# A change to a kernel

A Trainium2 kernel in Tile for eight cores. Each change is traced through the code before it is run; then its result is given, and at the end why.

## The inputs

From the reference program:

~~~python
D_MODEL = 1024
BATCH = 1
SEQ = 512
DEPTH = 2
DEC_BATCH = 1
DEC_SEQ = 512
PAST_LEN = 128
N_MIXERS = 2
EXPAND = 2
D_INNER = EXPAND * D_MODEL
N_HEADS = 8
DA_HEAD_DIM = D_INNER // (2 * N_HEADS)
DA_V_DIM = 2 * DA_HEAD_DIM
DA_QK_WIDTH = 2 * N_HEADS * DA_HEAD_DIM
DA_IN = 2 * DA_QK_WIDTH + 2 * D_INNER
ROPE_THETA = 10000.0
Q_BLOCK = 128
RET_QK_DIM = D_MODEL // N_HEADS
RET_V_DIM = D_INNER // N_HEADS
RET_QK_WIDTH = N_HEADS * RET_QK_DIM
RET_IN = 2 * RET_QK_WIDTH + 2 * D_INNER
RET_CHUNK = 128
RET_ROT_BASE = 10000.0
N_ATTN_LAYERS = (DEPTH + 1) // 2
N_RET_LAYERS = DEPTH // 2
NORM_EPS = 1e-6
SUBLN_EPS = 1e-5
kernel_name = "diffattn_retnet_bidir_encoder"
_drawn_inputs = setup_float32
def setup_float32(seed: int = 0) -> dict:
    key = jax.random.key(0)
    ks = jax.random.split(key, 16)
    f32 = jnp.float32
    base_decay = jnp.log(-jnp.log1p(-(2.0 ** (-5.0 - jnp.arange(N_HEADS, dtype=f32)))))
    return {
        "x_prompt": jax.random.normal(ks[0], (BATCH, SEQ, D_MODEL), f32),
        "x_sample": jax.random.normal(ks[1], (DEC_BATCH, DEC_SEQ, D_MODEL), f32),
        "norm_g": 1.0 + 0.02 * jax.random.normal(ks[2], (DEPTH, D_MODEL), f32),
        "da_w_in": jax.random.normal(ks[3], (N_ATTN_LAYERS, D_MODEL, DA_IN), f32) * D_MODEL ** -0.5,
        "da_lambda_q1": 0.1 * jax.random.normal(ks[4], (N_ATTN_LAYERS, DA_HEAD_DIM), f32),
        "da_lambda_k1": 0.1 * jax.random.normal(ks[5], (N_ATTN_LAYERS, DA_HEAD_DIM), f32),
        "da_lambda_q2": 0.1 * jax.random.normal(ks[6], (N_ATTN_LAYERS, DA_HEAD_DIM), f32),
        "da_lambda_k2": 0.1 * jax.random.normal(ks[7], (N_ATTN_LAYERS, DA_HEAD_DIM), f32),
        "da_subln_g": 1.0 + 0.02 * jax.random.normal(ks[8], (N_ATTN_LAYERS, DA_V_DIM), f32),
        "da_w_out": jax.random.normal(ks[9], (N_ATTN_LAYERS, D_INNER, D_MODEL), f32) * D_INNER ** -0.5,
        "ret_w_in": jax.random.normal(ks[10], (N_RET_LAYERS, D_MODEL, RET_IN), f32) * D_MODEL ** -0.5,
        "ret_decay_fwd": base_decay[None] + 0.1 * jax.random.normal(ks[11], (N_RET_LAYERS, N_HEADS), f32),
        "ret_decay_bwd": base_decay[None] + 0.1 * jax.random.normal(ks[12], (N_RET_LAYERS, N_HEADS), f32),
        "ret_subln_g": 1.0 + 0.02 * jax.random.normal(ks[13], (N_RET_LAYERS, RET_V_DIM), f32),
        "ret_w_out": jax.random.normal(ks[14], (N_RET_LAYERS, D_INNER, D_MODEL), f32) * D_INNER ** -0.5,
        "final_norm_g": 1.0 + 0.02 * jax.random.normal(ks[15], (D_MODEL,), f32),
    }
def setup_float32(seed=0):
    import zlib
    import numpy as np
    out = dict(_drawn_inputs(seed))
    spreads = {}
    factors = {'da_lambda_q1': 6.61, 'da_subln_g': 5.263, 'ret_subln_g': 5.626, 'final_norm_g': 2.862}
    for name, (base, spread) in spreads.items():
        noise = np.random.default_rng([zlib.crc32(name.encode()), seed]).standard_normal(out[name].shape)
        drawn = base * np.exp(spread * noise) if base else spread * noise
        out[name] = __import__('jax').numpy.asarray(drawn.astype(out[name].dtype))
    for name, factor in factors.items():
        out[name] = (out[name] * factor).astype(out[name].dtype)
    return out
def setup_inputs():
    return {k: jnp.asarray(v).astype(jnp.bfloat16) for k, v in setup_float32(0).items()}
~~~

## The kernel

This version passes the check below. Parts that the changes do not touch are left out, as marked.

~~~python
import math
import numpy as np
import ml_dtypes
import concourse.bass as bass
from concourse import mybir
from concourse.libnrt import TRN2_NUM_CORES_PER_NODE, CoreAddress, get_dma_mask_from_physical, logical_to_physical_core_id
BF = mybir.dt.bfloat16
F32 = mybir.dt.float32
AF = mybir.ActivationFunctionType
ALU = mybir.AluOpType
AX = mybir.AxisListType
GROUPS = [list(range(8))]
# ... lines 13 to 16 left out
NA = 5
LAMBDA_INIT = 0.8 - 0.6 * math.exp(-0.3 * 0)
def input_shard_spec():
    return {}
def _tables():
    pos = np.arange(S, dtype=np.float32)
    inv0 = (10000.0 ** (-np.arange(0, HD, 2, dtype=np.float32) / HD)).astype(np.float32)
    inv1 = (1.0 / (10000.0 ** np.linspace(0.0, 1.0, HD // 2, dtype=np.float32))).astype(np.float32)
    out = []
    for inv in (inv0, inv1):
        ang = inv[:, None] * pos[None, :]
        c, s = np.cos(ang), np.sin(ang)
        out.append(np.concatenate([c, c], 0))
# ... lines 30 to 59 stand in the diff
        self.bufs, self.tasks, self.release, self.bias = bufs, {}, {}, 0.0
    def add(self, name, eng, dur, fn, deps=(), acq=(), rel=(), at=0.0, prio=0.0, use=()):
        assert name not in self.tasks, name
        self.tasks[name] = (fn, list(deps))
    def emit(self):
        names, done = list(self.tasks), set()
        assert sorted(ORDER) == list(range(len(names)))
        for i in ORDER:
            fn, deps = self.tasks[names[i]]
            assert done.issuperset(deps), names[i]
            fn()
            done.add(names[i])
def kernel(tc, ins, outs):
    nc = tc.nc
    from contextlib import ExitStack
    with ExitStack() as ctx:
# ... lines 76 to 84 left out
        hTa = wts.tile([128, NA, 512], BF, name="hTa", tag="w2vg")
        hTb = wts.tile([128, 8 - NA, 512], BF, name="hTb", tag="w2qk")
# ... lines 87 to 90 left out
        def load_x(eng, i):
            eng.dma_start(out=xt[:, i, :], in_=ins["x_prompt"][0, i * 128:(i + 1) * 128, :])
        nc.scalar.dma_start(out=grow[:], in_=ins["norm_g"][:, :].rearrange("l (kt p) -> (l kt) p", p=128))
# ... lines 94 to 102 left out
        def load_w1(i):
            return nc.sync.dma_start(
                out=w1[:, :, i * 256:(i + 1) * 256],
                in_=ins["da_w_in"][0, :, bass.ds(pid * 256 + i * 2048, 256)].rearrange("(kt p) c -> p kt c", p=128),
# ... lines 107 to 109 left out
        for hf in range(2):
            for g in range(2):
                nc.sync.dma_start(
                    out=xs[1][hf * 64 + g * 32:hf * 64 + g * 32 + 32, :],
                    in_=ins["x_sample"][0, bass.ds(pid * 32 + g * 256, 32), hf * 512:(hf + 1) * 512])
# ... lines 115 to 123 left out
        wo1 = wts.tile([128, 16, 1024], BF, name="wo1")
        gf = const.tile([128, 512], BF, name="gf")
        gf4 = const.tile([128, 256], BF, name="gf4")
        nc.sync.dma_start(out=tab[:, 0:2, :], in_=tab_d[:, 0:2, :])
        load_w1(2)
        load_w1(3)
        for i, n in enumerate(("da_lambda_q1", "da_lambda_k1", "da_lambda_q2", "da_lambda_k2")):
            nc.sync.dma_start(out=lq[:, i, :], in_=ins[n][0, :].partition_broadcast(128))
        for l, n in enumerate(("da_subln_g", "ret_subln_g")):
            nc.sync.dma_start(out=sgT[:, l, :], in_=ins[n][0, :].rearrange("(ft p) -> p ft", p=128))
# ... lines 134 to 143 stand in the diff
                    mybir.DependencyClass.Sync, mybir.DependencyReason.DATA), reason="after the exchange")
        def loads_a(trigger):
# ... lines 146 to 152 stand in the diff
                )
            W["w2qk"] = wts.tile([128, 8, 256], BF, name="w2qk", tag="w2qk")
            W["w2vg"] = wts.tile([128, 8, 512], BF, name="w2vg", tag="w2vg")
            for (w, o, base, mul, n) in (("w2qk", 0, 0, 128, 128), ("w2qk", 128, 1024, 128, 128),
                                         ("w2vg", 0, 2048, 256, 256), ("w2vg", 256, 4096, 256, 256)):
                nc.sync.dma_start(
                    out=W[w][:, :, o:o + n],
                    in_=ins["ret_w_in"][0, :, bass.ds(pid * mul + base, n)].rearrange("(kt p) c -> p kt c", p=128),
                )
            nc.sync.dma_start(out=tab[:, 2:4, :], in_=tab_d[:, 2:4, :])
            for hf in range(2):
                nc.sync.dma_start(out=gf[hf * 64:(hf + 1) * 64, :],
                                  in_=ins["final_norm_g"][hf * 512:(hf + 1) * 512].partition_broadcast(64))
            for q in range(4):
                nc.sync.dma_start(out=gf4[q * 32:(q + 1) * 32, :],
                                  in_=ins["final_norm_g"][q * 256:(q + 1) * 256].partition_broadcast(32))
        def loads_b(trigger, part):
            if part == 0:
                W["wo2"] = wts.tile([128, 16, 1024], BF, name="wo2", tag="wo2")
            ds = [nc.sync.dma_start(
                out=W["wo2"][:, c * 2:(c + 1) * 2, :],
                in_=ins["ret_w_out"][0, c * 256:(c + 1) * 256, :].rearrange("(kt p) n -> p kt n", p=128))
                for c in range(part * 4, part * 4 + 4)]
            after(ds[:1], trigger)
        P = Plan(dict(s=4, mm=2, t=2, pre=4, rt1=2, rt2=2, e=2, a=2, og=4, th=2, xn=2))
# ... lines 178 to 183 left out
        gT = const.tile([128, 2, 8], BF, name="gT")
        gT32 = const.tile([128, 8], F32, name="gT32")
        nlam = const.tile([128, 1], F32, name="nlam")
        sg = const.tile([128, 2, 2], F32, name="sg")
        dtab = const.tile([128, 896], BF, name="dtab")
        w2p = wts.tile([128, 8, 2, 2, 64], BF, name="w2p")
        st = [dict() for _ in range(2)]
        ROPE_ENG = ("DVE", "POOL")
        G = {}
        def t_slot():
            return ps.tile([128, 512], BF, name="tp", tag="t", bufs=2)[:]
        def send_slot(l, s, qb, ft):
            if s == 0:
# ... lines 197 to 199 left out
                return G[n][:, 2 * qb:2 * qb + 2, ft, :]
            g, r = qb // 2, qb % 2 * 4
# ... lines 202 to 218 left out
        P.add("warm", "PE", 2.6, f, at=0.4, acq=[("s", "z")], rel=["z"], prio=90)
        def f():
            gp = t_slot()[:, 0:16]
            nc.tensor.transpose(gp, grow[:], ident[0:16, 0:16])
            G["gp"] = gp
        P.add("gp", "PE", 0.1, f, at=2.6, acq=[("t", "gp")], prio=60)
        def f():
            nc.vector.tensor_copy(gT[:].rearrange("p l k -> p (l k)"), G["gp"])
        P.add("gT", "DVE", 0.08, f, ["gp"])
        def f():
            nc.vector.tensor_copy(gT32[:], G["gp"][:, 0:8])
        P.add("gT32", "DVE", 0.08, f, ["gp"], rel=["gp"])
# ... lines 231 to 238 left out
        P.add("lam0", "DVE", 0.9, f, at=18.0)
# ... lines 240 to 247 left out
        P.add("lam", "DVE", 0.13, f, ["lam1"])
        for i in range(2):
            for two in range(2):
# ... lines 251 to 254 left out
                P.add(f"w2p{i}{two}", "POOL", 0.55, f, ["got_w2qk"])
# ... lines 256 to 260 left out
        P.add("iota", "POOL", 0.85, f, at=4.0, prio=-50)
        def f():
            dexp = const.tile([128, 2], F32, name="dexp")
            nc.scalar.activation(dexp[:], dec[:], AF.Exp)
            G["dexp"] = dexp
        P.add("dexp", "ACT", 0.1, f, at=18.0)
        def f():
            dneg = const.tile([128, 1], F32, name="dneg")
            nc.vector.tensor_scalar(dneg[:], G["dexp"][:, 0:1], -1.0, None, ALU.mult)
            nc.vector.tensor_scalar(dp, it, 0.0, dneg[:], ALU.max, ALU.mult)
        P.add("dp0", "DVE", 0.7, f, ["dexp", "iota"], at=24.0)
        def f():
            nc.vector.tensor_scalar(it, it, 0.0, G["dexp"][:, 1:2], ALU.min, ALU.mult)
# ... lines 274 to 280 stand in the diff
            nc.scalar.activation(dtab[:], dp, AF.Exp, bias=kbias[:])
        P.add("dtab", "ACT", 1.0, f, ["dp2"])
        def none():
            pass
        def loading(name, dep, durs, at=0.0):
            prev = [dep] if dep else []
# ... lines 287 to 292 stand in the diff
                prev = [n]
        last = []
        def to_rank0(cc, sem, buf, rows):
            for arm in tc.SwitchCoreId([mybir.EngineType.Pool], n=TRN2_NUM_CORES_PER_NODE):
                rank = arm.logical % 8
                phys = [logical_to_physical_core_id(arm.logical - rank + r, arm.node_id_4) for r in range(8)]
                masks = [None] + [get_dma_mask_from_physical(phys[r], phys[0]) for r in range(1, 8)]
                if rank:
                    to = CoreAddress.from_physical(phys[0])
                    cc.remote_dma(rows(rank), rows(0), remote_sem=sem, pid=to.pnc, routing_id=to.rid,
                                  dma_engine_mask=masks[rank])
                else:
                    cc.wait_inc(sem, sum(bin(m).count("1") for m in masks[1:]), acquire=[buf])
        def exchange(group, stream, open_deps, parts):
# ... lines 307 to 310 left out
            P.add(f"{group}_open", "POOL", 0.1, f, list(open_deps) + last)
            P.add(f"{group}_rdy", "NET", 0.05, none, [f"{group}_open"])
            P.add(f"{group}_rdx", "X", 0.8, none, [f"{group}_rdy"])
            for i, p in enumerate(parts):
                def f(i=i, p=p):
# ... lines 316 to 319 left out
                    inc = sum(cc.remote_dma_broadcast_einops(dst, src, remote_sem=cc.sems[i], **p["how"])
# ... lines 321 to 325 left out
                P.add(f"{k}_send", "POOL", 0.15, f, list(p["deps"]) + [f"{group}_rdx"])
# ... lines 327 to 330 left out
            P.add(f"{group}_close", "POOL", 0.01, f, [p["name"] + "_send" for p in parts])
# ... lines 332 to 336 left out
        for i in range(4):
            at = (4.2, 3.4, 5.0, 5.6)[i]
            for part, lo, hi, tag in (("a", 0, NA, "s"), ("b", NA, 8, "mm")):
                def f(i=i, part=part, lo=lo, hi=hi, tag=tag):
                    tp = ps.tile([128, hi - lo, 128], BF, name="xtp", tag=tag, bufs=P.bufs[tag])
                    for k in range(lo, hi):
                        nc.tensor.transpose(tp[:, k - lo, :], xt[:, i, k * 128:(k + 1) * 128], ident[:])
                    G[f"xtp{part}{i}"] = tp
                P.add(f"xT{part}{i}", "PE", 0.1 * (hi - lo), f, at=at, acq=[(tag, f"xtp{part}{i}")], prio=20 - i)
            for lo, hi in ((0, NA),) if i < 3 else ((0, 3), (3, NA)):
# ... lines 347 to 359 stand in the diff
                sq = wk.tile([128, 1024], BF, name=f"dsq{i}", tag="e")
                if i < 3:
                    nc.scalar.activation(sq[:], xt[:, i, :], AF.Square, accum_out=acc)
                else:
                    nc.vector.scalar_tensor_tensor(sq[:], xt[:, i, :], 1.0, xt[:, i, :], ALU.mult, ALU.mult,
                                                   accum_out=acc)
            P.add(f"xss{i}", "ACT" if i < 3 else "DVE", 1.1, f, [], at=at, prio=-20)
        def f():
            nc.vector.tensor_scalar(xms[:], dss[:], 1.0 / 1024, NORM_EPS, ALU.mult, ALU.add)
        P.add("xms", "DVE", 0.07, f, [f"xss{i}" for i in range(4)])
        def f():
            rsqrt(xr[:, 0, :], xms[:])
        P.add("xpow", "POOL", 1.0, f, ["xms"])
# ... lines 373 to 375 left out
        P.add("xr23", "DVE", 0.14, f, ["xpow"])
        def f():
            nc.vector.tensor_scalar(xr[:, 1, :], xr[:, 0, :], 0.5, None, ALU.mult)
        P.add("xr1", "DVE", 0.07, f, ["xpow"])
# ... lines 380 to 383 left out
        P.add("diag", "DVE", 0.8, f, ["xpow"])
# ... lines 385 to 389 left out
        P.add("rb", "PE", 1.0, f, ["diag"], acq=[("s", "rb")])
        def f():
            nc.vector.tensor_tensor(tabr[:], tab[:, 0:2, :], G["rb"][:].unsqueeze(1).to_broadcast([128, 2, 512]), ALU.mult)
        P.add("tabr", "DVE", 1.15, f, ["rb"], rel=["rb"], at=10.5)
        def hk(l, s, k):
            if l == 0 and s == 0:
                return hTa[:, k, :] if k < NA else hTb[:, k - NA, :]
            return st[s]["hT"][:, k, :]
        def rstd_tasks(k, src, deps, at=0.0, pm=0, width=512, use=()):
            def f():
                sq = wk.tile([128, width], BF, name=f"sq{width}")
                G["ss" + k] = wk.tile([128, 1], F32, name="ss")
                nc.scalar.activation(sq[:], src(), AF.Square, accum_out=G["ss" + k][:])
            P.add("ss" + k, "ACT", 0.1 + width / 930, f, deps, at=at, use=use)
            def f():
# ... lines 405 to 411 stand in the diff
            P.add("ms" + k, "DVE", 0.07, f, ["mp" + k], rel=["mp" + k])
            def f():
                G["r" + k] = wk.tile([128, 1], F32, name="rstd")
                rsqrt(G["r" + k][:], G["ms" + k][:])
            P.add("r" + k, "POOL", 0.5, f, ["ms" + k])
        def gather(l, s, src, deps, open_deps, follow=None, at=0.0):
            k = f"{l}{s}"
            rstd_tasks(k, src, deps, at)
            def f():
# ... lines 421 to 427 stand in the diff
                    nc.tensor.transpose(tp[:, j].rearrange("p a b -> p (a b)"), G["xn" + k][:, j * 128:(j + 1) * 128],
                                        ident[:])
                G["tp" + k] = tp
            P.add("tp" + k, "PE", 0.35, f, ["xn" + k], acq=[("t", "tp" + k)], rel=["xn" + k])
            def f():
                hs = act.tile([128, 2, 4, 64], BF, name=f"hs{k}", tag=f"hs{s}")
                G["hs" + k] = hs
                for hf in range(2):
                    nc.vector.tensor_tensor(
                        hs[:, hf], G["tp" + k][:, :, hf, :],
                        gT[:, l, hf * 4:(hf + 1) * 4].unsqueeze(2).to_broadcast([128, 4, 64]), ALU.mult)
            P.add("hs" + k, "DVE", 0.7, f, ["tp" + k, "gT"], rel=["tp" + k])
            def dst():
                st[s]["hT"] = act.tile([128, 8, 512], BF, name=f"hT{k}", tag=f"hT{s}")
                return st[s]["hT"][:]
            def src2():
                h = G["hs" + k][:].rearrange("p a b c -> p (a b) c")
                if s == 0:
                    return [(st[s]["hT"][:].rearrange("p k (r t) -> p k r t", r=8), h)]
                return [(st[s]["hT"][:, :, g * 256:(g + 1) * 256].rearrange("p k (r t) -> p k r t", r=8),
                         h[:, :, g * 32:(g + 1) * 32]) for g in range(2)]
            exchange("g_ag" + k, f"s{s}", open_deps, [dict(
                name="ag" + k, wire=2.91, dst=dst, src=src2, how=dict(repeat="R p k t -> S p k R t"),
                deps=["hs" + k], follow=follow)])
        def proj_tasks(name, steps, make, deps, dur, at=0.0, chunk=4, more=None, prio=0):
            n = len(steps)
            for c in range(0, n, chunk):
# ... lines 455 to 459 left out
                d = list(deps) if c == 0 else [f"{name}.{c - chunk}"]
                d += more[c] if more else []
                P.add(f"{name}.{c}" if c + chunk < n else name, "PE", dur * chunk, f, d,
                      acq=[("mm", name)] if c == 0 else [], at=at, prio=prio)
        def mm_tile():
            return ps.tile([128, 512], F32, name="mm", tag="mm", bufs=2)
        def head_proj(n, l, s, lhs, deps, at=0.0):
            if n == "qk000":
                ks = [5, 0, 1, 2, 6, 3, 4, 7]
                more = [["xb3.5"], ["xa3.0"], [], [], ["xb3.6"], ["xa3"], [], ["xb3"]]
                deps = [d for d in deps if d not in ("xa3", "xb3")]
            else:
                ks, more = range(8), None
            proj_tasks(n, [(lambda: G[n][:], lambda k=k: lhs(k), lambda k=k: hk(l, s, k), j == 0, j == 7)
                           for j, k in enumerate(ks)], mm_tile, deps, 0.262, at, chunk=1 if more else 4, more=more, prio=200 if more else 0)
        def token_proj(n, l, s, j, w, c0, deps, at=0.0):
            proj_tasks(n, [(lambda i=i: G[n][:, i % 2 * 256:i % 2 * 256 + 256],
                            lambda i=i, k=k: hk(l, s, k)[:, i * 128:(i + 1) * 128],
                            lambda k=k: w()[:, k, c0:c0 + 256], k == 0, k == 7)
                           for i in (2 * j, 2 * j + 1) for k in range(8)], mm_tile, deps, 0.131, at, chunk=8)
        def vg(l, s, j, w, cv, cg, deps, at=0.0):
# ... lines 481 to 484 left out
            token_proj("vp" + k, l, s, j, w, cv, deps, at)
            token_proj("gp" + k, l, s, j, w, cg, deps, at)
# ... lines 487 to 495 left out
            P.add("v" + k, "ACT", 0.72 if raw else 0.5, f, ["vp" + k] + xd, rel=["vp" + k])
            def f():
                th = wk.tile([128, 2, 256], BF, name="th")
                G["th" + k] = th
                p = G["gp" + k][:].rearrange("p (a b) -> p a b", a=2)
                if raw:
                    for i in range(2):
                        nc.scalar.activation(th[:, i, :], p[:, i, :], AF.Tanh, scale=xr[:, 1, 2 * j + i:2 * j + i + 1])
                else:
                    nc.scalar.activation(th[:], p, AF.Tanh, scale=0.5)
            P.add("th" + k, "ACT", 0.72 if raw else 0.5, f, ["gp" + k] + xd, acq=[("th", "th" + k)], use=["gp" + k])
            def f():
                if "g" + str(l) not in st[s]:
                    st[s]["g" + str(l)] = act.tile([128, 4, 256], BF, name=f"g{l}{s}", tag=f"g{s}")
# ... lines 510 to 516 stand in the diff
                (nc.gpsimd if eng == "POOL" else nc.vector).tensor_tensor(
                    G["rt1" + k][:], G["pre" + k][:], get_tab()[:, t0, :], ALU.mult)
            P.add("rt1" + k, eng, 1.05 if eng == "POOL" else 0.34, f, deps, acq=[("rt1", "rt1" + k)], rel=["pre" + k])
            def f():
                t2 = wk.tile([128, 512], BF, name="rt2")
                G["rt2" + k] = t2
                for a, b in ((0, 64), (64, 0)):
                    nc.vector.tensor_tensor(t2[a:a + 64], G["pre" + k][b:b + 64], get_tab()[b:b + 64, t0 + 1, :], ALU.mult)
            P.add("rt2" + k, "DVE", 0.68, f, deps, acq=[("rt2", "rt2" + k)], rel=["pre" + k])
            def f():
                nc.vector.tensor_tensor(dst(), G["rt1" + k][:], G["rt2" + k][:], ALU.add)
            P.add(fin, "DVE", 0.34, f, ["rt1" + k, "rt2" + k], rel=["rt1" + k, "rt2" + k])
        def gate_tasks(l, s, qb, eps, root, extra):
            k = f"{l}{s}{qb}"
            def f():
                sq = wk.tile([128, 256], BF, name="osq")
                G["oss" + k] = wk.tile([128, 1], F32, name="oss", bufs=4)
                nc.scalar.activation(sq[:], G["o" + k], AF.Square, scale=root(), accum_out=G["oss" + k][:])
            P.add("oss" + k, "ACT", 0.45, f, ["o" + k] + extra, use=["o" + k])
            def f():
                G["or" + k] = wk.tile([128, 1], F32, name="orstd", bufs=4)
# ... lines 538 to 549 stand in the diff
                    nc.tensor.transpose(tp[:, ft, :], G["og" + k][:, ft * 128:(ft + 1) * 128], ident[:])
                G["otp" + k] = tp
            P.add("otp" + k, "PE", 0.16, f, ["og" + k], acq=[("t", "otp" + k)], rel=["og" + k])
            def f():
                for ft in range(2):
                    nc.scalar.activation(send_slot(l, s, qb, ft), G["otp" + k][:, ft, :].rearrange(
                        "p (a b) -> p a b", a=2 if s == 0 else 4), AF.Copy, scale=sg[:, l, ft:ft + 1])
            P.add("oT" + k, "ACT", 0.5, f, ["otp" + k, "lam0"], rel=["otp" + k])
        def o_tile():
            return o_slot()
        def av(l, s, qb, deps):
            k = f"{l}{s}{qb}"
            def f():
                G["o" + k] = o_tile()
# ... lines 564 to 570 stand in the diff
            def dst():
                G[f"oR{l}{s}{x}"] = act.tile([128, 8, 2 * n], BF, name=f"oR{l}{s}{x}", tag=f"oR{s}{x}")
                return G[f"oR{l}{s}{x}"][:]
            def src():
                return [(G[f"oR{l}{s}{x}"][:], G[f"oT{l}{s}{x}"][:].rearrange("p s a b -> p s (a b)"))]
            qbs = range(4) if g is None else (2 * g, 2 * g + 1)
            return dict(name=f"a2a{l}{s}{x}", wire=0.73 if g is None else 0.36, dst=dst, src=src,
                        how=dict(rearrange="R P S F -> S P R F"), deps=[f"oT{l}{s}{qb}" for qb in qbs], follow=follow)
        def a2a(l, s, open_deps, follow=None):
            exchange(f"g_a2a{l}{s}", f"s{s}", open_deps, [a2a_part(l, s, follow)])
        def outproj(l, s, wo, at=0.0, g=None, res=None, tag="mm"):
# ... lines 582 to 586 left out
            def add(name, f, d, deps, first):
                P.add(name, "PE", d, f, deps, acq=[(tag, "y" + k)] if first else [], at=at)
# ... lines 589 to 596 left out
            if res:
                add(f"yr{k}", f, 2 * dur, [f"xlo{s}", f"a2a{k}_send"], True)
            for p in range(4):
                def f(p=p):
# ... lines 601 to 603 left out
                    for kt in range(p * 4, p * 4 + 4):
                        for q in range(Q):
                            nc.tensor.matmul(G["y" + k][q * n:(q + 1) * n, :], oR[:, kt // 2, kt % 2 * n:kt % 2 * n + n],
                                             wo()[:, kt, q * C:(q + 1) * C], start=(kt == 0 and not res), stop=(kt == 15))
                add(f"y{k}" if p == 3 else f"y{k}.{p}", f, 4 * dur,
                    [f"a2a{k}", "ld_wo1" if l == 0 else "ld_wo2"] + ([f"yr{k}"] if res else []) if p == 0 else [f"y{k}.{p - 1}"], p == 0 and not res)
        def residual(s, xres):
            k = f"0{s}"
            def f():
                xn = act.tile([128, 512], F32, name=f"x{k}n")
                nc.vector.tensor_tensor(xn[:], G["y" + k][:], xres(), ALU.add)
                G["x" + k] = xn
            P.add("x" + k, "DVE", 0.66, f, ["y" + k], rel=["y" + k])
# ... lines 617 to 621 left out
            P.add(f"xhi{s}", "POOL", 0.6, f, ["xn1" + str(s)])
# ... lines 623 to 625 left out
            P.add(f"xlo{s}", "POOL", 1.1, f, [f"xhi{s}"])
        def layer0(s, deps):
            for h in range(2):
                for i in range(2):
# ... lines 630 to 632 left out
                    head_proj(n, 0, s, lambda kt, c0=c0: w1[:, kt, c0:c0 + 128], deps, at=8.9 if i else 7.0)
# ... lines 634 to 636 left out
                    P.add("e" + n, "ACT", 0.5, f, [n], rel=[n], acq=[("pre", "pre" + k)])
# ... lines 638 to 643 left out
            for j in range(2):
                vg(0, s, j, lambda: w1, 512, 768, deps, at=13.5)
            for qb in range(4):
                k = f"0{s}{qb}"
                for h in range(2):
                    def f(qb=qb, h=h, k=k):
                        G[f"sc{k}{h}"] = ps.tile([128, 512], F32, name="sc", tag="s", bufs=4)
                        nc.tensor.matmul(G[f"sc{k}{h}"][:], st[s]["q"][:, h, qb * 128:(qb + 1) * 128],
                                         st[s]["k"][:, h, :], start=True, stop=True)
                    P.add(f"sc{k}{h}", "PE", 0.262, f, [f"rope{s}0{h}", f"rope{s}1{h}"], acq=[("s", f"sc{k}{h}")])
                    def f(qb=qb, h=h, k=k):
# ... lines 655 to 659 left out
                    P.add(f"nm{k}{h}", "DVE", 0.6, f, [f"sc{k}{h}"] + ([f"nm{k}0"] if h else []),
                          acq=[("e", "e" + k)] if h == 0 else [], use=[f"sc{k}{h}"])
                    def f(qb=qb, h=h, k=k):
                        nc.scalar.activation(G["e" + k][:, h, :], G[f"sc{k}{h}"][:], AF.Exp,
                                             bias=G["nm" + k][:, h:h + 1], accum_out=G["sm" + k][:, h:h + 1])
                    P.add(f"ex{k}{h}", "ACT", 0.66, f, [f"nm{k}{h}"], rel=[f"sc{k}{h}"])
                def f(qb=qb, k=k):
                    e, sm = G["e" + k], G["sm" + k]
                    c2 = wk.tile([128, 2], F32, name="c2")
                    nc.vector.reciprocal(c2[:, 0:1], sm[:, 1:2])
                    nc.vector.tensor_scalar(c2[:, 1:2], c2[:, 0:1], sm[:, 0:1], nlam[:], ALU.mult, ALU.mult)
                    e2 = wk.tile([128, 512], BF, name="e2")
                    nc.vector.tensor_scalar(e2[:], e[:, 1, :], c2[:, 1:2], None, ALU.mult)
# ... lines 673 to 686 stand in the diff
                        nc.tensor.transpose(tp[:, kb, :], G["a" + k][:, kb * 128:(kb + 1) * 128], ident[:])
                    G["atp" + k] = tp
                P.add("atp" + k, "PE", 0.32, f, ["mix" + k], acq=[("t", "atp" + k)], rel=["a" + k])
                def f(qb=qb, k=k):
                    if qb == 0:
                        st[s]["aT0"] = act.tile([128, 4, 512], BF, name=f"aT{s}", tag=f"aT{s}")
                    nc.scalar.copy(st[s]["aT0"][:, :, qb * 128:(qb + 1) * 128], G["atp" + k])
                P.add("aT" + k, "ACT", 0.5, f, ["atp" + k] + ([f"aT0{s}0"] if qb else []), rel=["atp" + k])
                av(0, s, qb, ["aT" + k])
                gate_tasks(0, s, qb, lambda k=k: G["es" + k][:],
                           lambda qb=qb: xr[:, 2, qb:qb + 1] if s == 0 else 1.0 / 16, ["es" + k])
        def layer1(s):
            deps = [f"ag1{s}"]
            for i in range(2):
                k = f"{s}2{i}"
                n = "rq" + k
                head_proj(n, 1, s, lambda kt, i=i: w2p[:, kt, i, :, :].rearrange("p a b -> p (a b)"), deps + W2P)
# ... lines 704 to 706 left out
                P.add("e" + n, "ACT", 0.5, f, [n], rel=[n], acq=[("pre", "pre" + k)])
# ... lines 708 to 711 left out
                rope(k, dst, 2, "DVE", lambda: tab, ["e" + n], "rope" + k)
            for j in range(2):
                vg(1, s, j, lambda: W["w2vg"], 0, 256, deps + ["ld_w2vg"])
            for kb in range(4):
                k = f"1{s}{kb}"
                def f(kb=kb, k=k):
                    r = st[s]["r"]
                    G["rsc" + k] = ps.tile([128, 512], F32, name="rsc", tag="s", bufs=4)
                    nc.tensor.matmul(G["rsc" + k][:], r[:, 1, kb * 128:(kb + 1) * 128], r[:, 0, :], start=True, stop=True)
                P.add("rsc" + k, "PE", 0.262, f, [f"rope{s}20", f"rope{s}21"], acq=[("s", "rsc" + k)])
                def f(kb=kb, k=k):
                    if kb == 0:
# ... lines 724 to 730 stand in the diff
        def wts_ya():
            return w1[:].rearrange("p a b -> p (a b)")
        def final(s, g=None):
            x = "" if g is None else str(g)
            n = 64 if g is None else 32
            k, Q = f"1{s}{x}", 128 // n
            C = 1024 // Q
            if g is None:
                def f():
                    G["x" + k] = act.tile([128, 512], F32, name=f"x{k}n", tag="x01n")
                    nc.vector.tensor_tensor(G["x" + k][:], G["y" + k][:], G[f"x0{s}"][:], ALU.add)
                P.add("x" + k, "DVE", 0.66, f, ["y" + k, "xlo1"], rel=["y" + k])
# ... lines 743 to 750 left out
            P.add("yb" + k, "DVE", 0.05 + C / 840, f, ["rf" + k], rel=["y" + k] if g is not None else [])
            def dst():
                return wts_ya()[:, (s * 2 + (g or 0)) * 2048:(s * 2 + (g or 0)) * 2048 + 8 * C]
            def f():
                for q in range(Q):
                    eng = nc.scalar if q % 2 and g == 1 else nc.sync
                    rows = outs[s][0, :, :] if g is None else outs[s][0, g * 256:(g + 1) * 256, :]
                    eng.dma_start(out=rows[:, q * C:(q + 1) * C].rearrange("(r t) c -> t r c", r=8),
                                  in_=G["ya" + k][q * n:(q + 1) * n, :, :])
            P.add("store" + k, "X", 2.0, f, ["fin" + k])
            P.add("stored" + k, "NET", 3.2 if g is None else 1.7, none, ["store" + k])
            P.add("end" + k, "X", 2.0, none, ["stored" + k])
# ... lines 763 to 776 stand in the diff
        gather(0, 1, lambda: xs[1][:], [], [], loads_a, at=12.5)
        P.bias = B1
        layer0(1, ["ag01"])
        P.bias = B0
# ... lines 781 to 789 stand in the diff
        P.bias = B0
        layer1(0)
        P.bias = B1
        layer1(1)
        P.bias = B0
        a2a(1, 0, ["v101"])
        outproj(1, 0, lambda: W["wo2"], tag="s")
        ends = [final(0)]
        P.bias = B1
        for g in range(2):
            outproj(1, 1, lambda: W["wo2"], g=g, res=(lambda: G["xhi1"], lambda: G["xlo1"]), tag="s")
            ends.append(final(1, g))
        exchange("g_tail", "s1", [f"{x}0{t}{j}" for x in ("vp", "gp") for t in range(2) for j in range(2)], [a2a_part(1, 1, g=0), a2a_part(1, 1, g=1)] + ends)
        P.emit()
~~~

## The check

Each version is built for the chip and then run in the instruction-level simulator with its race detector on. The run must end, and the outputs must be finite and agree with the reference within bounds. A version can fail by a data race, a semaphore race, a deadlock, NaN or inf, wrong values, a read of memory that it has not written, or a refusal by the build. The simulator fills memory that was never written with NaN and refuses most reads of bytes that still belong to an earlier tile. Tile gives a tile its slot at its first write; tiles of one tag take their slots in the order in which the code first writes them, while other ready work may be reordered; a deadlock over slots is found when the kernel is built. The race detector takes semaphore waits and drains, with what follows from them, as order. Queue order serves between TensorE's matmuls and transposes, except in the row-tile case below; on another engine it does not order a compute instruction's write after an earlier compute instruction's read, whatever the distance. It also counts as data races, when nothing orders them, two engines on one PSUM bank and 32-partition quadrant, reads included; two matmuls from different row tiles of one tiling mode into one bank and quadrant; and two Pool instructions in which different Q7 cores both read or both write the same 16 partitions, the cores being counted from each operand's start partition. A wait on an engine's compute instruction covers its earlier compute instructions. Most reads of SBUF or PSUM bytes last written under another tensor's name are refused, padding included.

## Change 1, to the kernel above

~~~diff
--- before.py
+++ after.py
@@ -30,30 +30,29 @@
         out.append(np.concatenate([s, -s], 0))
     return np.stack(out, 1).astype(ml_dtypes.bfloat16)
 ORDER = [
-    191, 192, 0, 193, 1, 2, 3, 23, 26, 22, 11, 17, 24, 25, 18, 27, 19, 20, 28, 32, 29, 30, 33, 34, 36, 37, 35, 76,
-    31, 39, 77, 78, 79, 80, 38, 81, 21, 82, 83, 88, 84, 40, 41, 89, 44, 100, 90, 42, 43, 45, 184, 185, 94, 186, 46,
-    187, 101, 188, 47, 92, 189, 102, 91, 95, 190, 48, 93, 113, 194, 96, 86, 197, 51, 12, 98, 106, 195, 4, 114, 85,
-    5, 97, 107, 87, 117, 99, 103, 152, 104, 300, 49, 110, 120, 196, 168, 153, 136, 198, 105, 154, 121, 52, 50, 199,
-    6, 122, 13, 123, 200, 155, 53, 124, 108, 301, 54, 302, 201, 156, 125, 109, 202, 157, 126, 55, 115, 111, 158,
-    128, 116, 129, 56, 112, 160, 118, 159, 127, 203, 204, 169, 161, 57, 137, 205, 170, 119, 138, 162, 14, 58, 206,
-    139, 163, 171, 15, 140, 130, 208, 210, 141, 59, 172, 131, 216, 164, 142, 173, 132, 60, 62, 217, 16, 165, 207,
-    133, 144, 143, 174, 218, 134, 211, 61, 145, 9, 135, 209, 219, 176, 175, 220, 212, 146, 177, 63, 268, 213, 214,
-    236, 147, 178, 269, 64, 148, 166, 222, 179, 221, 65, 215, 167, 7, 149, 270, 229, 180, 237, 8, 238, 181, 150,
-    239, 10, 255, 151, 240, 182, 271, 183, 252, 272, 223, 241, 303, 306, 66, 304, 273, 242, 284, 230, 226, 305, 274,
-    307, 67, 233, 308, 243, 275, 253, 68, 285, 309, 254, 256, 286, 310, 257, 69, 244, 311, 319, 287, 245, 231, 258,
-    320, 312, 70, 321, 246, 288, 313, 260, 247, 224, 314, 259, 261, 315, 289, 248, 262, 316, 317, 263, 276, 318,
-    225, 264, 277, 290, 322, 278, 325, 71, 323, 326, 227, 232, 279, 291, 228, 280, 292, 265, 234, 249, 266, 293,
-    235, 267, 294, 327, 72, 281, 324, 328, 250, 295, 282, 375, 251, 296, 283, 73, 376, 297, 298, 354, 378, 74, 299,
-    379, 355, 329, 332, 330, 360, 356, 75, 331, 357, 361, 358, 359, 333, 362, 363, 334, 364, 365, 335, 336, 386,
-    337, 347, 380, 348, 384, 349, 382, 381, 366, 340, 387, 341, 367, 342, 385, 343, 383, 373, 370, 344, 338, 345,
-    374, 346, 339, 368, 377, 350, 353, 351, 470, 406, 394, 407, 369, 395, 408, 396, 388, 409, 371, 471, 400, 352,
-    472, 389, 372, 410, 401, 412, 390, 397, 411, 402, 391, 413, 403, 398, 404, 414, 418, 405, 416, 399, 419, 415,
-    417, 392, 426, 420, 393, 422, 427, 473, 421, 476, 474, 516, 423, 424, 429, 517, 475, 518, 430, 442, 444, 440,
-    438, 425, 439, 441, 431, 428, 445, 432, 443, 433, 435, 452, 458, 453, 446, 459, 454, 464, 447, 460, 434, 455,
-    465, 448, 456, 477, 436, 466, 449, 457, 437, 450, 478, 451, 461, 467, 519, 479, 520, 521, 462, 480, 463, 468,
-    490, 481, 469, 491, 492, 482, 522, 523, 493, 524, 483, 494, 484, 485, 503, 495, 504, 486, 496, 505, 497, 506,
-    525, 498, 526, 507, 499, 527, 508, 528, 509, 529, 510, 530, 511, 512, 487, 531, 534, 532, 533, 500, 488, 513,
-    501, 489, 514, 502, 515,
+    172, 173, 0, 174, 1, 2, 3, 22, 26, 23, 11, 24, 18, 17, 25, 27, 19, 20, 33, 32, 29, 36, 28, 37, 34, 38, 30, 39,
+    31, 57, 58, 35, 59, 60, 21, 61, 62, 63, 64, 69, 40, 65, 41, 70, 44, 81, 71, 43, 42, 165, 45, 166, 82, 46, 87,
+    167, 83, 72, 168, 73, 75, 67, 74, 88, 169, 12, 84, 66, 170, 91, 85, 76, 171, 94, 77, 86, 175, 68, 178, 47, 176,
+    78, 101, 79, 117, 95, 102, 80, 133, 103, 118, 96, 98, 4, 48, 177, 97, 119, 281, 13, 5, 104, 6, 14, 99, 120, 179,
+    121, 15, 100, 122, 180, 105, 123, 191, 106, 181, 136, 107, 16, 125, 182, 192, 124, 108, 183, 89, 193, 134, 194,
+    90, 184, 135, 137, 109, 195, 92, 149, 152, 150, 185, 138, 93, 151, 186, 153, 110, 139, 154, 111, 126, 197, 155,
+    112, 282, 187, 49, 127, 283, 113, 141, 140, 156, 128, 157, 196, 188, 198, 142, 114, 189, 158, 129, 143, 190,
+    199, 159, 144, 130, 50, 51, 200, 265, 201, 160, 131, 217, 132, 115, 266, 212, 145, 116, 218, 267, 161, 213, 146,
+    219, 202, 10, 162, 268, 9, 215, 52, 147, 163, 269, 220, 7, 148, 252, 221, 236, 164, 8, 210, 216, 270, 284, 287,
+    53, 285, 222, 211, 271, 286, 233, 214, 249, 223, 54, 288, 289, 272, 224, 234, 250, 290, 235, 237, 251, 291, 253,
+    238, 254, 273, 292, 300, 225, 203, 226, 255, 293, 204, 274, 239, 301, 302, 257, 207, 294, 205, 295, 258, 240,
+    256, 296, 275, 297, 241, 276, 298, 242, 259, 277, 299, 227, 260, 243, 303, 278, 228, 306, 304, 307, 261, 206,
+    244, 229, 262, 279, 208, 263, 245, 280, 209, 264, 246, 308, 305, 309, 230, 247, 248, 231, 354, 232, 310, 341,
+    313, 55, 311, 355, 312, 56, 342, 358, 314, 343, 344, 315, 345, 346, 316, 317, 335, 318, 328, 329, 336, 321, 330,
+    322, 347, 337, 323, 324, 339, 348, 325, 338, 319, 326, 351, 340, 349, 327, 320, 365, 363, 331, 361, 334, 332,
+    451, 367, 362, 356, 368, 357, 366, 364, 350, 359, 452, 333, 453, 360, 369, 352, 381, 370, 353, 375, 382, 371,
+    387, 376, 393, 383, 388, 372, 377, 394, 384, 389, 378, 385, 399, 395, 390, 386, 397, 400, 396, 398, 379, 391,
+    401, 414, 392, 402, 380, 403, 415, 404, 412, 417, 418, 423, 413, 419, 416, 421, 420, 373, 425, 374, 405, 424,
+    454, 426, 457, 455, 497, 406, 422, 498, 456, 499, 407, 409, 445, 433, 446, 439, 434, 447, 427, 440, 408, 435,
+    428, 448, 441, 449, 458, 410, 429, 450, 442, 459, 411, 436, 443, 430, 460, 444, 503, 437, 461, 504, 438, 505,
+    484, 462, 431, 485, 432, 486, 463, 500, 487, 501, 464, 488, 502, 465, 466, 471, 489, 472, 467, 490, 473, 491,
+    474, 506, 492, 507, 475, 493, 508, 476, 512, 513, 477, 478, 514, 479, 480, 468, 509, 515, 510, 494, 511, 469,
+    481, 495, 470, 482, 496, 483,
 ]
 class Plan:
     def __init__(self, bufs):
@@ -134,10 +133,6 @@
         for i, n in enumerate(("ret_decay_fwd", "ret_decay_bwd")):
             nc.sync.dma_start(out=dec[:, i:i + 1], in_=ins[n][0, bass.ds(pid, 1)].partition_broadcast(128))
         W = {}
-        for c in range(4):
-            nc.sync.dma_start(
-                out=wo1[:, c * 2:(c + 1) * 2, :],
-                in_=ins["da_w_out"][0, c * 256:(c + 1) * 256, :].rearrange("(kt p) n -> p kt n", p=128))
         def after(dmas, trigger):
             for d in dmas:
                 tc.add_manual_dep(d.ins, trigger.ins.name, mybir.DependencyInfo(
@@ -146,7 +141,7 @@
             after([nc.sync.dma_start(out=xs[0][hf * 64:(hf + 1) * 64, :],
                                      in_=ins["x_prompt"][0, bass.ds(pid * 64, 64), hf * 512:(hf + 1) * 512])
                    for hf in range(2)], trigger)
-            for c in range(4, 8):
+            for c in range(8):
                 nc.sync.dma_start(
                     out=wo1[:, c * 2:(c + 1) * 2, :],
                     in_=ins["da_w_out"][0, c * 256:(c + 1) * 256, :].rearrange("(kt p) n -> p kt n", p=128),
@@ -274,7 +269,7 @@
         P.add("dp1", "DVE", 0.6, f, ["dp0"])
         def f():
             nc.gpsimd.tensor_tensor(dp, dp, it, ALU.add)
-        P.add("dp2", "POOL", 2.0, f, ["dp1"], at=24.0)
+        P.add("dp2", "POOL", 2.05, f, ["dp1"], at=24.0)
         def f():
             kbias = const.tile([128, 1], F32, name="kbias")
             nc.vector.memset(kbias[:], -0.5 * math.log(HD))
@@ -287,6 +282,7 @@
             if dep and dep.endswith("send"):
                 P.add(name + ".lat", "X", 1.5, none, prev, at=at)
                 prev = [name + ".lat"]
+            durs = [sum(durs)]
             for i, d in enumerate(durs):
                 n = name if i == len(durs) - 1 else f"{name}.{i}"
                 P.add(n, "NET", d, none, prev, at=at, prio=100.0)
@@ -347,13 +343,13 @@
                 def f(i=i, lo=lo, hi=hi):
                     nc.vector.tensor_tensor(hTa[:, lo:hi, i * 128:(i + 1) * 128], G[f"xtpa{i}"][:, lo:hi, :],
                                             gT[:, 0, lo:hi].unsqueeze(2).to_broadcast([128, hi - lo, 128]), ALU.mult)
-                P.add(f"xa{i}" if hi == NA else "xa3.0", "DVE", 0.02 + 0.143 * (hi - lo), f, [f"xTa{i}", "gT"], rel=[f"xtpa{i}"])
+                P.add(f"xa{i}" if hi == NA else "xa3.0", "DVE", 0.02 + 0.143 * (hi - lo), f, [f"xTa{i}", "gT"] + (["xa3.0"] if lo else []), rel=[f"xtpa{i}"])
             for ks in (range(NA, 8),) if i < 3 else ([k] for k in range(NA, 8)):
                 def f(i=i, ks=ks):
                     for k in ks:
                         nc.scalar.activation(hTb[:, k - NA, i * 128:(i + 1) * 128], G[f"xtpb{i}"][:, k - NA, :], AF.Copy,
                                              scale=gT32[:, k:k + 1])
-                P.add(f"xb{i}" if ks[-1] == 7 else f"xb3.{ks[0]}", "ACT", 0.25 * len(ks), f, [f"xTb{i}", "gT32"],
+                P.add(f"xb{i}" if ks[-1] == 7 else f"xb3.{ks[0]}", "ACT", 0.25 * len(ks), f, [f"xTb{i}", "gT32"] + ([f"xb3.{ks[0] - 1}"] if i == 3 and ks[0] > NA else []),
                       rel=[f"xtpb{i}"])
             def f(i=i):
                 acc = dss[:, i:i + 1]
@@ -405,7 +401,7 @@
                 mp = ps.tile([128, 1], F32, name="mp", tag="t", bufs=2)[:]
                 nc.tensor.matmul(mp, pair[:, pm, :], G["ss" + k][:], start=True, stop=True)
                 G["mp" + k] = mp
-            P.add("mp" + k, "PE", 0.05, f, ["ss" + k], acq=[("t", "mp" + k)])
+            P.add("mp" + k, "PE", 0.13, f, ["ss" + k], acq=[("t", "mp" + k)])
             def f():
                 G["ms" + k] = wk.tile([128, 1], F32, name="ms")
                 nc.vector.tensor_scalar(G["ms" + k][:], G["mp" + k], 1.0 / 1024, NORM_EPS, ALU.mult, ALU.add)
@@ -421,7 +417,7 @@
                 xn = wk.tile([128, 512], BF, name="xn")
                 nc.vector.tensor_scalar(xn[:], src(), G["r" + k][:], None, ALU.mult)
                 G["xn" + k] = xn
-            P.add("xn" + k, "DVE", 0.3, f, ["r" + k], acq=[("xn", "xn" + k)])
+            P.add("xn" + k, "DVE", 0.4, f, ["r" + k], acq=[("xn", "xn" + k)])
             def f():
                 tp = t_slot().rearrange("p (a b c) -> p a b c", a=4, b=2)
                 for j in range(4):
@@ -510,7 +506,7 @@
                 nc.vector.scalar_tensor_tensor(
                     st[s]["g" + str(l)][:, two, :], G["th" + k][:], 1.0,
                     G["gp" + k][:].rearrange("p (a b) -> p a b", a=2), ALU.add, ALU.mult)
-            P.add("g" + k, "DVE", 0.66, f, ["th" + k], rel=["gp" + k, "th" + k])
+            P.add("g" + k, "DVE", 0.6, f, ["th" + k], rel=["gp" + k, "th" + k])
         def rope(k, dst, t0, eng, get_tab, deps, fin):
             def f():
                 G["rt1" + k] = wk.tile([128, 512], BF, name="rt1")
@@ -538,12 +534,12 @@
                 oms = wk.tile([128, 1], F32, name="oms", bufs=4)
                 nc.gpsimd.tensor_scalar(oms[:], G["oss" + k][:], eps(), None, ALU.add)
                 rsqrt(G["or" + k][:], oms[:])
-            P.add("or" + k, "POOL", 0.7, f, ["oss" + k] + extra)
+            P.add("or" + k, "POOL", 0.82, f, ["oss" + k] + extra)
             def f():
                 G["og" + k] = wk.tile([128, 256], BF, name="og", bufs=4)
                 nc.vector.scalar_tensor_tensor(G["og" + k][:], G["o" + k], G["or" + k][:], st[s][f"g{l}"][:, qb, :],
                                                ALU.mult, ALU.mult)
-            P.add("og" + k, "DVE", 0.36, f, ["or" + k, f"g{l}{s}{qb // 2}"], acq=[("og", "og" + k)], rel=["o" + k])
+            P.add("og" + k, "DVE", 0.4, f, ["or" + k, f"g{l}{s}{qb // 2}"], acq=[("og", "og" + k)], rel=["o" + k])
             def f():
                 tp = t_slot()[:, 0:256].rearrange("p (a b) -> p a b", a=2)
                 for ft in range(2):
@@ -564,7 +560,7 @@
                 for kb in range(4):
                     nc.tensor.matmul(G["o" + k], st[s][f"aT{l}"][:, kb, qb * 128:(qb + 1) * 128], st[s][f"v{l}"][:, kb, :],
                                      start=(kb == 0), stop=(kb == 3))
-            P.add("o" + k, "PE", 0.56, f, deps + [f"v{l}{s}{i}" for i in range(2)], acq=[("s", "o" + k)])
+            P.add("o" + k, "PE", 0.53, f, deps + [f"v{l}{s}{i}" for i in range(2)], acq=[("s", "o" + k)])
         def a2a_part(l, s, follow=None, g=None):
             x = "" if g is None else str(g)
             n = 64 if g is None else 32
@@ -673,14 +669,14 @@
                     a = wk.tile([128, 512], BF, name="a")
                     nc.vector.tensor_tensor(a[:], e[:, 0, :], e2[:], ALU.add)
                     G["a" + k] = a
-                P.add("mix" + k, "DVE", 1.2, f, [f"ex{k}0", f"ex{k}1", "lam"], rel=["e" + k], acq=[("a", "a" + k)])
+                P.add("mix" + k, "DVE", 1.24, f, [f"ex{k}0", f"ex{k}1", "lam"], rel=["e" + k], acq=[("a", "a" + k)])
                 def f(qb=qb, k=k):
                     es = wk.tile([128, 1], F32, name="es", bufs=4)
                     sm = G["sm" + k]
                     nc.vector.tensor_scalar(es[:], sm[:, 0:1], sm[:, 0:1], xr[:, 3, qb:qb + 1] if s == 0 else SUBLN_EPS,
                                             ALU.mult, ALU.mult)
                     G["es" + k] = es
-                P.add("es" + k, "DVE", 0.07, f, ["mix" + k] + (["xr23"] if s == 0 else []), rel=["e" + k])
+                P.add("es" + k, "DVE", 0.16, f, ["mix" + k] + (["xr23"] if s == 0 else []), rel=["e" + k])
                 def f(qb=qb, k=k):
                     tp = t_slot().rearrange("p (a b) -> p a b", a=4)
                     for kb in range(4):
@@ -724,7 +720,7 @@
                         st[s]["aT1"] = act.tile([128, 4, 512], BF, name=f"pT{s}", tag=f"aT{s}")
                     t0 = 384 - 128 * kb
                     nc.vector.tensor_tensor(st[s]["aT1"][:, kb, :], G["rsc" + k][:], dtab[:, t0:t0 + 512], ALU.mult)
-                P.add("pT" + k, "DVE", 0.66, f, ["rsc" + k, "dtab"] + ([f"pT1{s}0"] if kb else []), rel=["rsc" + k])
+                P.add("pT" + k, "DVE", 0.6, f, ["rsc" + k, "dtab"] + ([f"pT1{s}0"] if kb else []), rel=["rsc" + k])
             for qb in range(4):
                 av(1, s, qb, [f"pT1{s}{kb}" for kb in range(4)])
                 gate_tasks(1, s, qb, lambda: SUBLN_EPS, lambda: 1.0 / 16, [])
@@ -763,14 +759,13 @@
             return dict(name="fin" + k, wire=0.4 if g is None else 0.2, dst=dst,
                         rows=lambda: lambda r: G["ya" + k][:, r, :], deps=["yb" + k])
         B0, B1 = 0.0, 0.0
-        loading("ld_wo1a", None, [1.59] * 4, at=15.1)
-        loading("ld_wo1", "ag01_send", [0.2, 0.2] + [1.59] * 4)
+        loading("ld_wo1", "ag01_send", [0.2, 0.2] + [1.59] * 8)
         loading("ld_w2qk", "ld_wo1", [1.46, 1.46])
         loading("ld_w2vg", "ld_w2qk", [1.56, 1.59])
         P.add("got_w2qk", "X", 1.8, none, ["ld_w2qk"])
         loading("ld_rest", "ld_w2vg", [0.8, 0.4, 0.3])
         loading("ld_wo2a", "a2a00_send", [1.59] * 4)
-        loading("ld_wo2", "ag10_send", [1.59] * 4)
+        loading("ld_wo2", "a2a01_send", [1.59] * 4)
         P.bias = B0
         layer0(0, [f"x{c}{i}" for c in "ab" for i in range(4)])
         P.bias = B0 + 20.0
@@ -781,9 +776,9 @@
         a2a(0, 0, ["v001"], lambda t: loads_b(t, 0))
         outproj(0, 0, lambda: wo1)
         residual(0, lambda: xs[0][:])
-        gather(1, 0, lambda: G["x00"][:], ["x00"], ["y00"], lambda t: loads_b(t, 1))
+        gather(1, 0, lambda: G["x00"][:], ["x00"], ["y00"])
         P.bias = B1
-        a2a(0, 1, ["v011"])
+        a2a(0, 1, ["v011"], lambda t: loads_b(t, 1))
         outproj(0, 1, lambda: wo1)
         residual(1, lambda: xs[1][:])
         gather(1, 1, lambda: G["x01"][:], ["x01"], ["y01"])
~~~

### Trace

1. Hunks, in order.
 - ORDER: 516 entries replace 535. This changes emission order and therefore first-write order per tag.
 - Early loads of `wo1` chunks 0–3 removed; `loads_a` now loads `range(8)`.
 - Duration constants (dp2, mp, xn, g, or, og, o, mix, es, pT) change; `add` stores only `fn` and `deps`.
 - `durs = [sum(durs)]`: each loading becomes one task.
 - `xa3` gains dep `xa3.0`; `xb3.6` gains `xb3.5`; `xb3` gains `xb3.6`.
 - `ld_wo1a` is gone; `ld_wo2` hangs on `a2a01_send`.
 - `loads_b(t, 1)` moves from the layer-1 gather of s=0 to `a2a(0, 1)`.

2. Does ORDER match the task count? Removed tasks: `ld_wo1a` 4, `ld_wo1` 6→1 is 5, `ld_w2qk` 1, `ld_w2vg` 1, `ld_rest` 2, `ld_wo2a` 3, `ld_wo2` 3, in all 19. 535−19=516, and the new top index is 515. `assert sorted(ORDER) == list(range(len(names)))` is consistent with that count.

3. Numbering by the `P.add` calls: warm 0, xTa0 17, xTa3 32, xa3.0 34, xa3 35, xb3.5 36, xb3.6 37, xb3 38, tabr 46. Then ld_wo1.lat 47, ld_wo1 48, ld_w2qk 49, ld_w2vg 50, got 51, ld_rest 52, wo2a.lat/wo2a 53/54, wo2.lat/wo2 55/56. Layer 0 of s=0 starts at 57, its query blocks at 101, 117, 133, 149; gather 01 is 165–178 (send 175); layer 0 of s=1 starts at 179. The old list starts that layer at 76, which is 57+19, so the numbering holds.

4. New deps: 36 comes before 37 before 38, and 34 before 35. The first projection: 57 needs xb3.5 (36), 58 needs 34, 61 needs 37, 62 needs 35, 64 needs 38. The list reads `36, 28, 37, 34, 38, 30, 39, 31, 57, 58, 35, 59, 60, 21, 61, 62`. All met. The split halves write disjoint columns, so the deps add order only.

5. Is `wo1` read before its load? The tile is made once as `wts.tile([128, 16, 1024], BF, name="wo1")`; `range(8)` writes `c*2:(c+1)*2`, planes 0–1, 6–7 and 14–15 for c=0, 3 and 7, so all 16 planes. `loads_a` runs inside the send of ag01 (175). `outproj` reads at 288, with `ld_wo1` (48) in its deps; the list has 175, 47, 48 and much later 288. The DMAs are therefore traced before the readers, and Tile makes the read-after-write wait. The removed block carried no explicit wait.

6. Does the longer Sync stream block itself? `w2qk`/`w2vg` loads take the slots of `hTb`/`hTa`, released after the layer-0 projections of s=0. Those need w1, x and tables, all loaded by DMAs traced before `loads_a`. Nothing they need stands behind the new `wo1` DMAs, so there is no cycle.

7. `wo2`: part 0 makes the tile in the a2a00 send (284); part 1 runs in the a2a01 send (310), after it. Part 0 fills c 0–3 and part 1 c 4–7, planes 8–15. First reader is the y10 outproj (458), with dep `ld_wo2` (56), listed after 55 and 310. The gather call now has `follow=None`, the same default `a2a(1, 0, ...)` already uses.

8. Do exchanges stay in order? Opens 172, 281, 300, 307, 328, 451 appear in that order, with closes 178, 287, 306, 313, 334 each before the following open. 300 needs y00 (291) and follows it; 307 needs v011 (214) and follows it. The body of `exchange` is left out.

9. PSUM tag `mm` (2 slots). Early: xTb1 (23), xTb0 (18), xTb3 (33), xTb2 (28); releases 25 and 20 stand before 33 and 28. Then 57 (freed by 65), 69 (71), 81 (83), 87 (91), 75 (77), 94 (98), 96 (100), 179 (181), 191 (193), 89 (93). At 179 the only other live tile is 96's; at 89 the only other is 191's. Middle: 354 and 341 fill both; 358 frees one before 314. 318 frees y01 before 347. Never three live.

10. Tag `s` (4 slots). 101, 117, 133 live; 103 frees before 104. At 265 two output tiles (143, 159) remain, 217 makes four, and 267 frees one before 268. Layer 1: 365, 363, 361, 367 make four, with all layer-0 output tiles released by 230, 246, 262, 278 earlier. Then 445, 433, 439, 427 make four; 448 precedes y10 at 458. No acquisition waits on a release that depends on it.

11. Tag `e` (2): 134 follows 107 and 108; 150 follows 123 and 124; s=1: 234 follows 271 and 272, and 250 follows 223 and 224. Tag `t` (2): around 273, 225, 257, 294, 241, 298, acquisitions 257 and 294 follow releases 226 and 274, and 241 and 298 follow 295 and 258. Both close on these listed releases.

12. Allocation on first trip: `if qb == 0` for `aT0` is guarded by dep `aT0{s}0`: 274 comes after 226, 126 after 110. `if kb == 0` for pT: 362 precedes 368, 366, 364. For `r` in layer 1 of s=0 the finishing ropes now run 346 (i=1) before 340 (i=0), whereas the old list had i=0 first. The lines of that `dst` are left out, so its condition cannot be read. The rope tasks carry no dep on each other, unlike aT and pT. Nothing printed shows a failure.

13. Other moved readers: w2p (10, 9, 7, 8) follows 51 and precedes 341; 365 follows both 340 and 346; 369 follows all four pT and v (351, 358); 454 follows oT 374, 380, 386, 392. Engine and memory of every operand are unchanged, and no tile grows.

14. Weighing: ORDER appears consistent, slots never exceed their counts at the places counted, and both moved loads precede their readers. Riskiest new access is `outproj` reading the later-loaded `wo2` planes 8–15, closed by the dependency `"ld_wo1" if l == 0 else "ld_wo2"` and the same tile name. The residual risk is the unseen `dst` for `r` and the unseen exchange body. The forecast is a pass.

Verdict before the run: it passes the check (chance of passing: 84 in 100).

### Result

The version passed the check.

## Why change 1 passed

A near version read memory that it had not written, or went out of bounds:

~~~text
concourse.bass_interp.WorkerFailure: Worker process crashed during simulation: 1 (exit code 1), 2 (exit code 1), 3 (exit code 1), 4 (exit code 1), 5 (exit code 1), 6 (exit code 1), 7 (exit code 1), 8 (exit code 1)
Worker 1 raised RuntimeError: Attempt to read data for sbuf tensor hTa_114 (id: 9) accessed memory that's partially uninitialized
(The other workers' errors are in this exception's `raised`, and on stderr.)
~~~

From that version to this one (the hunks that bear on the fault; one other is left out):

~~~diff
--- before.py
+++ after.py
@@ -31,27 +31,27 @@
     return np.stack(out, 1).astype(ml_dtypes.bfloat16)
 ORDER = [
-    172, 173, 0, 174, 1, 3, 2, 22, 26, 23, 11, 24, 17, 25, 18, 19, 27, 20, 28, 29, 32, 30, 33, 35, 37, 39, 38, 36,
-    75, 31, 34, 57, 21, 58, 59, 60, 61, 62, 40, 63, 41, 64, 76, 65, 44, 77, 42, 43, 45, 165, 166, 69, 46, 70, 167,
-    66, 168, 67, 81, 71, 78, 169, 73, 96, 68, 82, 72, 12, 4, 170, 83, 79, 97, 5, 171, 89, 99, 80, 175, 74, 178, 47,
-    176, 84, 90, 100, 85, 101, 92, 149, 102, 117, 94, 150, 103, 48, 86, 95, 177, 151, 93, 13, 104, 98, 185, 105, 14,
-    281, 106, 152, 120, 6, 153, 186, 15, 107, 154, 179, 187, 155, 109, 188, 16, 87, 108, 156, 110, 118, 88, 189,
-    119, 157, 121, 180, 91, 190, 158, 133, 122, 111, 134, 159, 181, 123, 136, 112, 182, 197, 160, 135, 137, 113,
-    198, 124, 183, 138, 161, 125, 114, 199, 191, 139, 282, 126, 49, 283, 200, 115, 192, 162, 116, 140, 184, 141,
-    201, 193, 127, 142, 265, 194, 195, 163, 128, 50, 51, 217, 143, 266, 164, 129, 203, 196, 144, 218, 267, 145, 212,
-    130, 219, 202, 8, 146, 131, 10, 220, 132, 147, 52, 268, 221, 7, 252, 148, 233, 269, 9, 204, 222, 284, 287, 270,
-    53, 285, 223, 249, 213, 207, 286, 271, 225, 54, 215, 288, 226, 224, 216, 289, 272, 234, 290, 250, 235, 291, 253,
-    251, 254, 273, 292, 300, 236, 274, 205, 255, 293, 206, 301, 237, 302, 294, 256, 257, 208, 295, 210, 296, 258,
-    209, 238, 211, 297, 239, 298, 214, 299, 275, 227, 240, 276, 303, 306, 241, 304, 307, 228, 259, 277, 242, 229,
-    260, 278, 243, 279, 261, 244, 230, 280, 231, 245, 308, 262, 232, 305, 309, 263, 246, 341, 264, 247, 342, 248,
-    310, 335, 313, 343, 55, 311, 345, 336, 312, 344, 56, 346, 314, 337, 338, 315, 339, 340, 316, 317, 367, 318, 328,
-    354, 321, 355, 329, 330, 322, 349, 358, 323, 324, 350, 325, 319, 326, 352, 347, 320, 327, 353, 365, 331, 361,
-    334, 332, 451, 348, 362, 368, 356, 351, 366, 363, 357, 364, 452, 333, 453, 375, 359, 414, 376, 360, 377, 387,
-    399, 388, 378, 389, 369, 415, 370, 390, 371, 391, 400, 417, 392, 418, 379, 381, 401, 372, 393, 380, 403, 382,
-    402, 412, 383, 404, 394, 384, 413, 395, 397, 385, 405, 416, 396, 386, 398, 406, 419, 409, 423, 420, 373, 421,
-    374, 425, 422, 407, 454, 426, 457, 455, 497, 408, 424, 498, 456, 499, 433, 410, 427, 434, 411, 439, 428, 435,
-    458, 440, 429, 436, 459, 441, 430, 437, 445, 442, 438, 431, 460, 446, 432, 447, 461, 500, 448, 501, 471, 462,
-    443, 502, 449, 444, 472, 463, 473, 450, 464, 474, 465, 503, 466, 475, 504, 484, 467, 505, 476, 477, 485, 506,
-    478, 507, 479, 486, 508, 487, 480, 488, 509, 510, 489, 511, 490, 491, 468, 492, 493, 481, 512, 515, 513, 469,
-    514, 494, 482, 470, 495, 483, 496,
+    172, 173, 0, 174, 1, 2, 3, 22, 26, 23, 11, 24, 18, 17, 25, 27, 19, 20, 33, 32, 29, 36, 28, 37, 34, 38, 30, 39,
+    31, 57, 58, 35, 59, 60, 21, 61, 62, 63, 64, 69, 40, 65, 41, 70, 44, 81, 71, 43, 42, 165, 45, 166, 82, 46, 87,
+    167, 83, 72, 168, 73, 75, 67, 74, 88, 169, 12, 84, 66, 170, 91, 85, 76, 171, 94, 77, 86, 175, 68, 178, 47, 176,
+    78, 101, 79, 117, 95, 102, 80, 133, 103, 118, 96, 98, 4, 48, 177, 97, 119, 281, 13, 5, 104, 6, 14, 99, 120, 179,
+    121, 15, 100, 122, 180, 105, 123, 191, 106, 181, 136, 107, 16, 125, 182, 192, 124, 108, 183, 89, 193, 134, 194,
+    90, 184, 135, 137, 109, 195, 92, 149, 152, 150, 185, 138, 93, 151, 186, 153, 110, 139, 154, 111, 126, 197, 155,
+    112, 282, 187, 49, 127, 283, 113, 141, 140, 156, 128, 157, 196, 188, 198, 142, 114, 189, 158, 129, 143, 190,
+    199, 159, 144, 130, 50, 51, 200, 265, 201, 160, 131, 217, 132, 115, 266, 212, 145, 116, 218, 267, 161, 213, 146,
+    219, 202, 10, 162, 268, 9, 215, 52, 147, 163, 269, 220, 7, 148, 252, 221, 236, 164, 8, 210, 216, 270, 284, 287,
+    53, 285, 222, 211, 271, 286, 233, 214, 249, 223, 54, 288, 289, 272, 224, 234, 250, 290, 235, 237, 251, 291, 253,
+    238, 254, 273, 292, 300, 225, 203, 226, 255, 293, 204, 274, 239, 301, 302, 257, 207, 294, 205, 295, 258, 240,
+    256, 296, 275, 297, 241, 276, 298, 242, 259, 277, 299, 227, 260, 243, 303, 278, 228, 306, 304, 307, 261, 206,
+    244, 229, 262, 279, 208, 263, 245, 280, 209, 264, 246, 308, 305, 309, 230, 247, 248, 231, 354, 232, 310, 341,
+    313, 55, 311, 355, 312, 56, 342, 358, 314, 343, 344, 315, 345, 346, 316, 317, 335, 318, 328, 329, 336, 321, 330,
+    322, 347, 337, 323, 324, 339, 348, 325, 338, 319, 326, 351, 340, 349, 327, 320, 365, 363, 331, 361, 334, 332,
+    451, 367, 362, 356, 368, 357, 366, 364, 350, 359, 452, 333, 453, 360, 369, 352, 381, 370, 353, 375, 382, 371,
+    387, 376, 393, 383, 388, 372, 377, 394, 384, 389, 378, 385, 399, 395, 390, 386, 397, 400, 396, 398, 379, 391,
+    401, 414, 392, 402, 380, 403, 415, 404, 412, 417, 418, 423, 413, 419, 416, 421, 420, 373, 425, 374, 405, 424,
+    454, 426, 457, 455, 497, 406, 422, 498, 456, 499, 407, 409, 445, 433, 446, 439, 434, 447, 427, 440, 408, 435,
+    428, 448, 441, 449, 458, 410, 429, 450, 442, 459, 411, 436, 443, 430, 460, 444, 503, 437, 461, 504, 438, 505,
+    484, 462, 431, 485, 432, 486, 463, 500, 487, 501, 464, 488, 502, 465, 466, 471, 489, 472, 467, 490, 473, 491,
+    474, 506, 492, 507, 475, 493, 508, 476, 512, 513, 477, 478, 514, 479, 480, 468, 509, 515, 510, 494, 511, 469,
+    481, 495, 470, 482, 496, 483,
 ]
 class Plan:
@@ -344,5 +344,5 @@
                     nc.vector.tensor_tensor(hTa[:, lo:hi, i * 128:(i + 1) * 128], G[f"xtpa{i}"][:, lo:hi, :],
                                             gT[:, 0, lo:hi].unsqueeze(2).to_broadcast([128, hi - lo, 128]), ALU.mult)
-                P.add(f"xa{i}" if hi == NA else "xa3.0", "DVE", 0.02 + 0.143 * (hi - lo), f, [f"xTa{i}", "gT"], rel=[f"xtpa{i}"])
+                P.add(f"xa{i}" if hi == NA else "xa3.0", "DVE", 0.02 + 0.143 * (hi - lo), f, [f"xTa{i}", "gT"] + (["xa3.0"] if lo else []), rel=[f"xtpa{i}"])
             for ks in (range(NA, 8),) if i < 3 else ([k] for k in range(NA, 8)):
                 def f(i=i, ks=ks):
~~~

The place that could most easily have broken is the last quarter of `hTa`, columns 384 to 511, which `xa3.0` (planes 0 to 2) and `xa3` (planes 3 and 4) write separately. Apart from `qk000`, layer-0 projections for s=0 take `[f"x{c}{i}" for c in "ab" for i in range(4)]`, which names `xa3` and never `xa3.0`.

The near version's ORDER has `35, 37, 39, 38, 36, 75, 31, 34`. Task 75, the third projection's first half, reads k 0 to 3 over all 512 columns. It was emitted after `xa3` (35) but before `xa3.0` (34), so planes 0 to 2 of the last quarter were unwritten. `done.issuperset(deps)` held, because 34 was not among its dependencies. The message names `hTa_114` as "partially uninitialized"; it does not name the reader, but 75 is the only printed reader of `hTa` that this ORDER puts before 34.

In this version `(["xa3.0"] if lo else [])` makes `xa3` imply `xa3.0`, and ORDER has 34 before 35, with the readers outside `qk000`, 69, 75, 81, 95 and 97, later. The earlier passing kernel lacked that dependency; its ORDER alone, with 34 before 35, protected it. The rule is from the code and the message: a read must be emitted after the write of its bytes.

On a chip. No chip run of this version is shown, and a pass in the simulator leaves that open.

The trace in hindsight. Step 4 decided it: it checked 34 before 35, but only against tasks 57 to 64. It never listed 69, 75 and 81, nor the token projections' halves 95 and 97, whose dependencies omit `xa3.0`, so the hazard was closed in fact but not seen.

Step 4 is false in "disjoint columns": `xa3.0` and `xa3` write the same columns, 384 to 511, in disjoint planes, 0 to 2 and 3 to 4. Its "add order only" misses that `xa3` must stand for both halves in the other projections' dependencies.

Step 14 names the `wo2` read as riskiest; the near failure was in `hTa`. Steps 8 and 12 rested on left-out lines; the pass settles for the simulator their doubts about the exchange body and `dst` for `r`.

To carry over. When a hand-made emission order is replaced and a tile's write is split into several tasks, list every reader's declared dependencies and check that each half of the write is among them or implied by one.
